# Delta phase: two gate-matrix operations move from GpSimd to the Vector engine, and the substitution runs closer behind the scan

A Trainium2 kernel in raw Bass, reviewed for correctness before it was run.

## The reference

~~~python
import math
import jax, jax.numpy as jnp
from jax import lax
import numpy as np
D_MODEL = 1024
BATCH = 1
SEQ = 1024
DEPTH = 2
CTX_LEN = 256
GRID_W = 64
N_MIXERS = 2
EPS = 1e-6
FN_EXPAND = 2
FN_WIDTH = FN_EXPAND * D_MODEL
FN_GROUPS = 8
FN_GROUP_DIM = FN_WIDTH // FN_GROUPS
DN_HEADS = 8
DN_DK = 128
DN_DV = 256
DN_QK_WIDTH = DN_HEADS * DN_DK
DN_V_WIDTH = DN_HEADS * DN_DV
DN_QKV_WIDTH = 2 * DN_QK_WIDTH + DN_V_WIDTH
DN_PROJ_WIDTH = DN_QKV_WIDTH + DN_V_WIDTH + 4 * DN_HEADS
DN_CONV = 3
DN_CHUNK = 64
N_FOURIER_LAYERS = (DEPTH + 1) // 2
N_DELTA_LAYERS = DEPTH // 2
kernel_name = "hybrid_fourier_gdn_prefix_backbone"
def rmsnorm(x, g):
    xf = x.astype(jnp.float32)
    y = xf * lax.rsqrt(jnp.mean(xf * xf, axis=-1, keepdims=True) + EPS)
    return (y * g.astype(jnp.float32)).astype(x.dtype)
def l2norm(x):
    return x * lax.rsqrt(jnp.sum(x * x, axis=-1, keepdims=True) + EPS)
def adaln(cond, w, b):
    m = jax.nn.silu(cond) @ w + b
    return jnp.split(m, 3, axis=-1)
def fourier_mix(h, w_in, w_grp, w_out):
    u, z = jnp.split(h @ w_in, 2, axis=-1)
    b_, l_ = u.shape[:2]
    u = u.reshape(b_, l_, FN_GROUPS, FN_GROUP_DIM).astype(jnp.float32)
    f = jnp.real(jnp.fft.fft2(u, axes=(1, 3), norm="ortho")).astype(h.dtype)
    f = jnp.einsum("blgc,gcd->blgd", f, w_grp).reshape(b_, l_, FN_WIDTH)
    return (f * jax.nn.silu(z)) @ w_out
def short_conv_silu(u, w, rows, cols):
    b_, l_, ch = u.shape
    y = lax.conv_general_dilated(
        u.reshape(b_, rows, cols, ch), w[:, :, None, :].astype(u.dtype),
        window_strides=(1, 1), padding="SAME",
        dimension_numbers=("NHWC", "HWIO", "NHWC"), feature_group_count=ch)
    return jax.nn.silu(y.reshape(b_, l_, ch))
def gated_delta_chunked(q, k, v, g, beta, s0, with_output):
    b_, h_, l_, dk = q.shape
    dv = v.shape[-1]
    c_ = DN_CHUNK
    n_ = l_ // c_
    q = q.reshape(b_, h_, n_, c_, dk)
    k = k.reshape(b_, h_, n_, c_, dk)
    v = v.reshape(b_, h_, n_, c_, dv)
    g = jnp.cumsum(g.reshape(b_, h_, n_, c_), axis=-1)
    beta = beta.reshape(b_, h_, n_, c_)
    lower = jnp.tril(jnp.ones((c_, c_), dtype=bool))
    strict = jnp.tril(jnp.ones((c_, c_), dtype=bool), -1)
    diff = g[..., :, None] - g[..., None, :]
    decay = jnp.where(lower, jnp.exp(jnp.where(lower, diff, 0.0)), 0.0)
    kb = k * beta[..., None]
    kk = jnp.einsum("bhnid,bhnjd->bhnij", kb, k)
    a_mat = jnp.eye(c_, dtype=q.dtype) + jnp.where(strict, kk * decay, 0.0)
    rhs = jnp.concatenate([v * beta[..., None], kb * jnp.exp(g)[..., None]], axis=-1)
    sol = lax.linalg.triangular_solve(a_mat, rhs, left_side=True, lower=True, unit_diagonal=True)
    u, w = sol[..., :dv], sol[..., dv:]
    g_last = g[..., -1]
    k_tail = k * jnp.exp(g_last[..., None] - g)[..., None]
    to_scan = lambda t: jnp.moveaxis(t, 2, 0)
    if with_output:
        qk = jnp.einsum("bhnid,bhnjd->bhnij", q, k) * decay
        q_head = q * jnp.exp(g)[..., None]
        xs = tuple(map(to_scan, (u, w, k_tail, g_last, q_head, qk)))
    else:
        xs = tuple(map(to_scan, (u, w, k_tail, g_last)))
    def step(state, xs_c):
        u_c, w_c, kt_c, gl_c = xs_c[:4]
        v_new = u_c - jnp.einsum("bhcd,bhde->bhce", w_c, state)
        s_next = state * jnp.exp(gl_c)[..., None, None] + jnp.einsum("bhcd,bhce->bhde", kt_c, v_new)
        if with_output:
            qh_c, qk_c = xs_c[4:]
            o = jnp.einsum("bhcd,bhde->bhce", qh_c, state) + jnp.einsum("bhij,bhje->bhie", qk_c, v_new)
            return s_next, o
        return s_next, None
    s_final, o = lax.scan(step, s0, xs)
    if with_output:
        o = jnp.moveaxis(o, 0, 2).reshape(b_, h_, l_, dv)
    return o, s_final
def delta_project(h, w_in, conv_w, a_log, dt_bias, rows, cols):
    b_, l_, _ = h.shape
    p = h @ w_in
    qkv, z, a, bb = jnp.split(p, [DN_QKV_WIDTH, DN_QKV_WIDTH + DN_V_WIDTH,
                                  DN_QKV_WIDTH + DN_V_WIDTH + 2 * DN_HEADS], axis=-1)
    qkv = short_conv_silu(qkv, conv_w, rows, cols).astype(jnp.float32)
    q, k, v = jnp.split(qkv, [DN_QK_WIDTH, 2 * DN_QK_WIDTH], axis=-1)
    q = l2norm(q.reshape(b_, l_, DN_HEADS, DN_DK)).transpose(0, 2, 1, 3) * (DN_DK ** -0.5)
    k = l2norm(k.reshape(b_, l_, DN_HEADS, DN_DK)).transpose(0, 2, 1, 3)
    v = v.reshape(b_, l_, DN_HEADS, DN_DV).transpose(0, 2, 1, 3)
    a = a.astype(jnp.float32).reshape(b_, l_, 2, DN_HEADS)
    bb = bb.astype(jnp.float32).reshape(b_, l_, 2, DN_HEADS)
    g = -jnp.exp(a_log.astype(jnp.float32)) * jax.nn.softplus(a + dt_bias.astype(jnp.float32))
    beta = jax.nn.sigmoid(bb)
    g = jnp.transpose(g, (2, 0, 3, 1))
    beta = jnp.transpose(beta, (2, 0, 3, 1))
    return q, k, v, z, g, beta
def delta_output(o, z, norm_g, w_out):
    b_, h_, l_, dv = o.shape
    o = o * lax.rsqrt(jnp.mean(o * o, axis=-1, keepdims=True) + EPS) * norm_g.astype(jnp.float32)
    o = o.transpose(0, 2, 1, 3).reshape(b_, l_, h_ * dv).astype(z.dtype)
    return (o * jax.nn.silu(z)) @ w_out
def delta_mix(h_lat, h_ctx, w_in, conv_w, a_log, dt_bias, norm_g, w_out, rows, ctx_output):
    b_ = h_lat.shape[0]
    ql, kl, vl, zl, gl, bl = delta_project(h_lat, w_in, conv_w, a_log, dt_bias, rows, GRID_W)
    qc, kc, vc, zc, gc, bc = delta_project(h_ctx, w_in, conv_w, a_log, dt_bias, 1, h_ctx.shape[1])
    s0 = jnp.zeros((b_, DN_HEADS, DN_DK, DN_DV), jnp.float32)
    o_lat = 0.0
    o_ctx = 0.0
    for d in range(2):
        f = (lambda t: jnp.flip(t, axis=2)) if d == 1 else (lambda t: t)
        oc, s_ctx = gated_delta_chunked(f(qc), f(kc), f(vc), f(gc[d]), f(bc[d]), s0, ctx_output)
        ol, _ = gated_delta_chunked(f(ql), f(kl), f(vl), f(gl[d]), f(bl[d]), s_ctx, True)
        o_lat = o_lat + f(ol)
        if ctx_output:
            o_ctx = o_ctx + f(oc)
    out_lat = delta_output(o_lat, zl, norm_g, w_out)
    out_ctx = delta_output(o_ctx, zc, norm_g, w_out) if ctx_output else None
    return out_lat, out_ctx
def setup_inputs(seed: int = 0) -> dict:
    key = jax.random.key(seed)
    ks = jax.random.split(key, 20)
    f32 = jnp.float32
    D = D_MODEL
    nrm = lambda k, shape, s: jax.random.normal(k, shape, f32) * s
    log_dt = jax.random.uniform(ks[15], (N_DELTA_LAYERS, 2, DN_HEADS), f32,
                                math.log(1e-3), math.log(1e-1))
    dt = jnp.exp(log_dt)
    return {
        "x": nrm(ks[0], (BATCH, SEQ, D), 1.0),
        "c": nrm(ks[1], (BATCH, D), 1.0),
        "ctx": nrm(ks[2], (BATCH, CTX_LEN, D), 1.0),
        "c_ctx": nrm(ks[3], (D,), 1.0),
        "mod_w": nrm(ks[4], (DEPTH, D, 3 * D), 0.5 * D ** -0.5),
        "mod_b": nrm(ks[5], (DEPTH, 3 * D), 0.01),
        "norm_g": 1.0 + nrm(ks[6], (DEPTH, D), 0.01),
        "final_g": 1.0 + nrm(ks[7], (D,), 0.01),
        "fn_w_in": nrm(ks[8], (N_FOURIER_LAYERS, D, 2 * FN_WIDTH), D ** -0.5),
        "fn_w_grp": nrm(ks[9], (N_FOURIER_LAYERS, FN_GROUPS, FN_GROUP_DIM, FN_GROUP_DIM), FN_GROUP_DIM ** -0.5),
        "fn_w_out": nrm(ks[10], (N_FOURIER_LAYERS, FN_WIDTH, D), FN_WIDTH ** -0.5),
        "dn_w_in": nrm(ks[11], (N_DELTA_LAYERS, D, DN_PROJ_WIDTH), D ** -0.5),
        "dn_conv": nrm(ks[12], (N_DELTA_LAYERS, DN_CONV, DN_CONV, DN_QKV_WIDTH), 1.0 / DN_CONV),
        "dn_a_log": jnp.log(jax.random.uniform(ks[13], (N_DELTA_LAYERS, 2, DN_HEADS), f32, 1.0, 16.0)),
        "dn_dt_bias": dt + jnp.log(-jnp.expm1(-dt)),
        "dn_norm_g": 1.0 + nrm(ks[14], (N_DELTA_LAYERS, DN_DV), 0.01),
        "dn_w_out": nrm(ks[16], (N_DELTA_LAYERS, DN_V_WIDTH, D), DN_V_WIDTH ** -0.5),
    }
def reference(x, c, ctx, c_ctx, mod_w, mod_b, norm_g, final_g, fn_w_in, fn_w_grp, fn_w_out,
              dn_w_in, dn_conv, dn_a_log, dn_dt_bias, dn_norm_g, dn_w_out):
    rows = x.shape[1] // GRID_W
    h_lat, h_ctx = x, ctx
    cond_lat = c[:, None, :]
    cond_ctx = c_ctx[None, None, :]
    for i in range(DEPTH):
        last = i == DEPTH - 1
        mixer = i % N_MIXERS
        j = i // N_MIXERS
        sh_l, sc_l, gt_l = adaln(cond_lat, mod_w[i], mod_b[i])
        n_lat = rmsnorm(h_lat, norm_g[i]) * (1.0 + sc_l) + sh_l
        need_ctx = (not last) or mixer == 1
        if need_ctx:
            sh_c, sc_c, gt_c = adaln(cond_ctx, mod_w[i], mod_b[i])
            n_ctx = rmsnorm(h_ctx, norm_g[i]) * (1.0 + sc_c) + sh_c
        if mixer == 0:
            out_lat = fourier_mix(n_lat, fn_w_in[j], fn_w_grp[j], fn_w_out[j])
            out_ctx = fourier_mix(n_ctx, fn_w_in[j], fn_w_grp[j], fn_w_out[j]) if not last else None
        else:
            out_lat, out_ctx = delta_mix(n_lat, n_ctx, dn_w_in[j], dn_conv[j], dn_a_log[j],
                                         dn_dt_bias[j], dn_norm_g[j], dn_w_out[j], rows,
                                         not last)
        h_lat = h_lat + gt_l * out_lat
        if not last:
            h_ctx = h_ctx + gt_c * out_ctx
    return rmsnorm(h_lat, final_g)
_drawn_inputs = setup_inputs
def setup_inputs(seed=0):
    import zlib
    import numpy as np
    out = dict(_drawn_inputs(seed))
    spreads = {}
    factors = {'ctx': 29.168,
     'c_ctx': 29.956,
     'mod_b': 5.865,
     'norm_g': 8.0,
     'final_g': 34.193,
     'dn_norm_g': 59.831}
    for name, (base, spread) in spreads.items():
        noise = np.random.default_rng([zlib.crc32(name.encode()), seed]).standard_normal(out[name].shape)
        drawn = base * np.exp(spread * noise) if base else spread * noise
        out[name] = __import__('jax').numpy.asarray(drawn.astype(out[name].dtype))
    for name, factor in factors.items():
        out[name] = (out[name] * factor).astype(out[name].dtype)
    return out
~~~

## The kernel before

This version passed the check below.

Parts that the change does not touch are left out, as marked.

~~~python
from contextlib import ExitStack
import numpy as np
import concourse.bass as bass
from concourse import mybir
F32 = mybir.dt.float32
I32 = mybir.dt.int32
F32R = mybir.dt.float32r
ACT = mybir.ActivationFunctionType
ALU = mybir.AluOpType
AXX = mybir.AxisListType.X
P = 128
D = 1024
KT = D // P
LAT, CTX = 1024, 256
TOK = LAT + CTX
NL, NC_ = LAT // P, CTX // P
NT = NL + NC_
HL, HC = LAT // 2, CTX // 2
GW = 64
GR = LAT // GW
EPS = 1e-6
FG, FD = 8, 256
FW = FG * FD
H, DK, DV = 8, 128, 256
BIG = -1.0e30
KB = 1024
def bcast(ap, shape):
    return ap.broadcast_to(shape)
class Core:
    def __init__(self, nc):
# ... lines 31 to 43 left out
        self.psum = nc.alloc_psum_tensor("psum", [P, 8 * 512], F32)
        dr = lambda n, s: nc.dram_tensor(n, s, F32, kind="Internal").ap()
# ... lines 46 to 52 left out
        self.v_d = dr("v_scr", (TOK, FW))
    def at(self, name, shape, kb, dt=F32):
        if name not in self.placed:
            self.placed[name] = self.nc.alloc_sbuf_tensor_at(name, shape, dt, offset=self.base + int(kb * KB))
        return self.placed[name]
def split_parts(eng, hi, lo, x, signal, value):
    eng.tensor_copy(hi, x).then_inc(signal, 1)
    eng.wait_ge(signal, value)
    return eng.tensor_tensor(lo, x, hi.bitcast(F32), ALU.subtract)
def product3(pe, out, w, x, start, stop):
    pe.matmul(out, w[0], x[0], start=start, stop=False)
    pe.matmul(out, w[0], x[1], start=False, stop=False)
    return pe.matmul(out, w[1], x[0], start=False, stop=stop)
def sems(nc, stack, kept=None):
    def sem(name):
        handle = stack.enter_context(nc.semaphore(name))
# ... lines 69 to 72 left out
COL_MODB, COL_G, COL_C, COL_CC, COL_DN = 0, 48, 64, 72, 80
# ... lines 74 to 79 left out
def input_phase(core, io):
# ... lines 81 to 103 left out
    NCH = 12
    with ExitStack() as st:
# ... lines 106 to 119 left out
        def _(sp):
            sp.dma_start(core.ident[:], io["ident"]).then_inc(id_in, 16)
            r = lambda a: a.rearrange("(n p) -> n p", p=P)
            for lo, src in ((COL_MODB, io["mod_b"].rearrange("l (n p) -> (l n) p", p=P)),
                            (COL_G, io["norm_g"].rearrange("l (n p) -> (l n) p", p=P)),
                            (COL_C, io["c"].rearrange("l (n p) -> (l n) p", p=P)),
                            (COL_CC, r(io["c_ctx"])),
                            (COL_DN, io["dn_norm_g"].rearrange("l (n p) -> (l n) p", p=P))):
                sp.dma_start(rows[lo:lo + src.shape[0], :], src).then_inc(rows_in, 16)
            xv = io["x"][0].rearrange("(n p) d -> p n d", p=P)
            sp.dma_start(xn[:, 0:4, :], xv[:, 0:4, :]).then_inc(x_in[0], 16)
# ... lines 131 to 178 left out
        def _(dve):
# ... lines 180 to 227 left out
            for k in range(KT):
                dve.wait_ge(nT_hi, k + 1)
                dve.tensor_tensor(nTl[:, k, :], nT[:, k, :], nTh[:, k, :].bitcast(F32), ALU.subtract)
            mod_chunks(8, 4)
        @block.gpsimd
        def _(pool):
            pool.wait_ge(fold_rdy, 1)
            pool.tensor_tensor(xm[:, 0:4, :], xn[:, 0:4, :], xm[:, 0:4, :], ALU.subtract).then_inc(odd_rdy, 1)
            pool.tensor_tensor(xm[:, 4, :], xn[:, 8, :], xm[:, 4, :], ALU.subtract).then_inc(odd_rdy, 1)
        @block.tensor
        def _(pe):
# ... lines 239 to 293 left out
def z_phase(core, io):
# ... lines 295 to 306 left out
    TILES = FW // P
    SET = [0, 1536]
    with ExitStack() as st:
# ... lines 310 to 335 left out
        def _(pe):
            with pe.Fori(0, TILES // 2) as i:
                for s in range(2):
                    pe.wait_ge(w_rdy, i * 2 + (s + 1))
                    pe.wait_ge(zs_rdy, i * 2 + (s + 1))
                    for lo, c in ((0, 512), (512, 512), (1024, 256)):
                        for k in range(KT):
                            last = product3(pe, psum[:, SET[s] + lo:SET[s] + lo + c], [q[:, k, :] for q in w[s]],
                                            [q[:, k, lo:lo + c] for q in n], k == 0, k == KT - 1)
                    last.then_inc(z_mm, 1)
                    pe.wait_ge(mz_in[s], i * 16 + 16)
# ... lines 347 to 369 left out
        def _(dve):
            dve.sem_inc(mz_rdy, 2)
            for k in range(KT):
                dve.tensor_copy(pqTh[:, k, :], pqT[:, k, :]).then_inc(pq_hi, 1)
                dve.wait_ge(pq_hi, k + 1)
                dve.tensor_tensor(pqTl[:, k, :], pqT[:, k, :], pqTh[:, k, :].bitcast(F32), ALU.subtract)
            with dve.Fori(0, TILES // 2) as i:
                for s in range(2):
# ... lines 378 to 387 left out
def fourier_phase(core, io):
# ... lines 389 to 404 left out
    PQ, EO, CW = 0, 1536, 3072
    LC = 1024 + 2 * HC
    with ExitStack() as st:
# ... lines 408 to 460 left out
        def _(pe):
# ... lines 462 to 471 left out
            def p_q(g, m):
                pe.wait_ge(w_rdy, g * 2 + (m + 1))
                pe.wait_ge(pq_rdy, g * 2 + (m + 1))
                for lo, n in ((0, 512), (512, 512), (1024, 256)):
                    for k in range(KT):
                        last = product3(pe, psum[:, PQ + lo:PQ + lo + n], [q[:, k, :] for q in w[m]],
                                        [q[:, k, lo:lo + n] for q in pqT], k == 0, k == KT - 1)
                last.then_inc(pq_mm, 1)
            def e_o(g, s, m):
# ... lines 481 to 483 left out
                pe.wait_ge(f_rdy, g * 2 + (m + 1))
                for t, off, lo, n in ((0, 0, 0, HL), (1, 512, HL, HL), (0, 1024, LAT, HC), (1, 1024 + HC, LAT + HC, HC),
                                      (0, LC, HL, 2), (0, LC + 2, LAT + HC, 2)):
                    for k in range(2):
                        last = product3(pe, psum[:, EO + off:EO + off + n], [q[:, t, k, m * P:(m + 1) * P] for q in csw[s]],
                                        [q[:, k, lo:lo + n] for q in pq[s]], k == 0, k == 1)
                last.then_inc(eo_mm, 1)
            def body(g, s, gi):
# ... lines 492 to 523 left out
        def _(dve):
            dve.sem_inc(f_rdy, 1)
            dve.sem_inc(y_rdy, 2)
            def low_part(x, parts):
                return dve.tensor_tensor(parts[1], x, parts[0].bitcast(F32), ALU.subtract)
            def out(g, m):
                dve.wait_ge(es_rdy, g * 2 + (m + 1))
                for o, lo, L in ((512, 0, LAT), (1024 + HC, HL, CTX)):
                    t0, h = (0 if L == LAT else LAT), L // 2
                    for op, dst in ((ALU.subtract, f[:, m, t0 + 1:t0 + h]), (ALU.add, f[:, m, t0 + L - 1:t0 + h:-1])):
                        last = dve.tensor_tensor(dst, es[:, m, lo + 1:lo + h], psum[:, EO + o + 1:EO + o + h], op)
                last.then_inc(f_rdy, 1)
                dve.wait_ge(f_rdy, g * 2 + (m + 2))
# ... lines 537 to 559 left out
def output_phase(core, io, layer):
# ... lines 561 to 585 left out
    with ExitStack() as st:
# ... lines 587 to 723 left out
        def _(pool):
            def body(n, s, i, c):
                pool.wait_ge(t_free, n + 3)
                pool.sem_inc(core.carried, 1)
                hi, lo = (q[:, :, bass.ts(n, P)] for q in n1)
                pool.tensor_copy(hi, nf[s][:]).then_inc(hi_rdy, 1)
                pool.wait_ge(hi_rdy, n + 1)
                pool.tensor_tensor(lo, nf[s][:], hi.bitcast(F32), ALU.subtract).then_inc(n1_rdy, 1)
            if not last_layer:
                pool.sem_inc(n1_rdy, 2)
                tiles_loop(pool, body)
def project_phase(core, io):
# ... lines 736 to 739 left out
    PADR, PADC = GR + 2, GW + 2
    NPAD = PADR * PADC + CTX + 2
# ... lines 742 to 761 left out
    QO, KO, VO, ZO, AO = 0, D, 2 * D, 2 * D + FW, 2 * D + 2 * FW
# ... lines 763 to 765 left out
    SET = [0, 1536]
    FULL, LATO = ((0, 512), (512, 512), (1024, 256)), ((0, 512), (512, 512))
    with ExitStack() as st:
# ... lines 769 to 785 left out
        T = {"q": 0, "k": 2, "qT": 5, "v0": 7, "kT": 10, "v1": 13}
        NB = 16
# ... lines 788 to 835 left out
        def _(pe):
            pe.wait_ge(misc_in, 64)
            pe.wait_ge(wab_hi, 2)
            for lo, n in FULL:
                for k in range(KT):
                    last = product3(pe, psum[0:32, lo:lo + n], [q[:, k, :] for q in wabs], [q[:, k, lo:lo + n] for q in n1],
                                    k == 0, k == KT - 1)
            last.then_inc(abT_mm, 1)
# ... lines 844 to 852 left out
            with pe.Fori(0, H) as hh:
                def product(j, groups):
                    pe.wait_ge(w_rdy, hh * 6 + (j + 1))
                    pe.wait_ge(evac, hh * 6 + (j + 1))
                    for lo, n in groups:
                        for k in range(KT):
                            last = product3(pe, psum[:, SET[j % 2] + lo:SET[j % 2] + lo + n],
                                            [q[:, k, :] for q in w[j % 2]], [q[:, k, lo:lo + n] for q in n1],
                                            k == 0, k == KT - 1)
                    last.then_inc(mm, 1)
# ... lines 863 to 893 left out
        def _(act):
# ... lines 895 to 906 left out
            with act.Fori(0, H) as hh:
# ... lines 908 to 930 left out
                act.wait_ge(taps_used, hh + 1)
                for j, lo in ((0, hh), (1, hh + 8), (2, hh * 2 + 16), (3, hh * 2 + 17)):
                    last = act.activation(cwh[:, j, :], cw[:, bass.ds(lo, 1), :].rearrange("p a n -> p (a n)"), ACT.Copy)
                last.then_inc(taps, 1)
                cm = lambda t: t[:].rearrange("p (t c) -> p t c", c=P)
# ... lines 936 to 976 left out
        def _(dve):
# ... lines 978 to 984 left out
            ga = psum[:, 0:320].rearrange("p (n c) -> p n c", c=32)
            dt = ab[:, 0, :].unsqueeze(1).broadcast_to([P, NT, 16])
            n = [0]
            def link(ins):
# ... lines 989 to 991 left out
            link(dve.tensor_copy(gw[3][:], ga[:, :, 16:32]))
            link(dve.tensor_tensor(gw[0][:], ga[:, :, 0:16], dt, ALU.add))
            link(dve.tensor_scalar(gw[1][:], gw[0][:], -1.0, None, ALU.mult))
            link(dve.tensor_tensor(gw[1][:], gw[1][:], gw[0][:], ALU.max))
# ... lines 996 to 1009 left out
            with dve.Fori(0, H) as hh:
                NV = 8 + 3 * 10
# ... lines 1012 to 1028 left out
                        if t < 8:
                            chain(last)
                        if j and t in (4, 5):
                            last = dve.scalar_tensor_tensor(ac, c[:, t - 3:t - 3 + CTX], tap(t), ac, ALU.mult, ALU.add)
                            chain(last)
                    return last
                def norm(j, x, tiles, scale):
                    nb = (tiles + 3) // 4
                    dve.wait_ge(sq_rdy, hh * 5 + (2 if j == 0 else 5))
                    dve.reduce_sum(ssq[:, j, 2, 0:tiles], sq[:, 0:tiles, :], AXX).then_inc(red, 1)
                    dve.wait_ge(red, hh * 4 + (2 * j + 1))
                    dve.tensor_scalar(ssq[:, j, 0, 0:tiles], ssq[:, j, 2, 0:tiles], EPS, 1.0 / scale ** 2, ALU.add, ALU.mult).then_inc(var, 1)
                    dve.wait_ge(std, hh * 2 + (j + 1))
                    dve.reciprocal(ssq[:, j, 2, 0:tiles], ssq[:, j, 1, 0:tiles]).then_inc(red, 1)
                    dve.wait_ge(red, hh * 4 + (2 * j + 2))
                    dve.wait_ge(tfree, hh * NB + (2 + T["qk"[j]] + nb))
                    dve.tensor_tensor(x[:], x[:], ssq[:, j, 2, 0:tiles].unsqueeze(2).broadcast_to([P, tiles, P]),
                                      ALU.mult).then_inc(nrm, 1)
                dve.wait_ge(taps, hh + 1)
                convolve(0).then_inc(conv, 1)
                convolve(1).then_inc(conv, 1)
                norm(0, qt, NL, DK ** -0.5)
                convolve(2).then_inc(conv, 1)
                norm(1, kt, NT, 1.0)
                convolve(3).then_inc(conv, 1)
                dve.wait_ge(conv, hh * 4 + 4)
                dve.sem_inc(taps_used, 1)
                assert at[0] == NV
class Steps:
    def __init__(self, names):
        self.names = names.split()
        self.n = len(self.names)
    def done(self, step, name):
        return step * self.n + (self.names.index(name) + 1)
NB = 32
TOP = (5, 6)
SUBST = " ".join(f"m{k} a{k}" for k in range(NB - 1))
PE_EV = Steps("gb gp kk0 kk1 kk2 kk3 " + " ".join(f"rp{r}" for r in range(NB // 2)) + " x5 d5 t5 x6 t6 "
              + " ".join(f"{w}{p}" for w in ("ks", "vn", "o", "su") for p in range(4)))
ACT_EV = Steps("eg el tl dt hi tt x5 x6 vn0 vn1 vn2 vn3")
DVE_EV = Steps("gps td gm na0 na1 na2 na3 pt lo " + SUBST + " tr tu5 tt5 tt6 "
               + " ".join(f"{w}{p}" for w in ("r", "oa", "su") for p in range(4)))
POOL_EV = Steps("gc gms db bc z qg kg kta")
def delta_phase(core, io):
    nc, psum, ident = core.nc, core.psum, core.ident
    o = core.at("o", [P, NL, FW], 0)
    per = lambda n, shape, kb, dt=F32: [core.at(f"{n}_{d}", shape, 64 + 60 * d + kb, dt) for d in range(2)]
    S = per("S", [P, H, DV], 0)
    kq = per("kq", [P, H, 2, P], 8)
    kk = per("kk", [P, H, P], 16)
    v = per("v", [P, H, DV], 20)
    T = per("T", [P, H, P], 28)
    TT = per("TT", [P, H, P], 32)
    X = per("X", [P, H, P], 36)
    nA = per("nA", [P, H, P], 40)
    DT = per("DT", [P, H, P], 44)
    EG = per("EG", [P, H, P], 48)
    QG = per("QG", [P, H, P], 52)
    R = per("R", [P, H, NB], 56)
    tmp = per("tmp", [P, H, NB], 57)
    ahi = per("ahi", [P, H, NB], 58, F32R)
    alo = per("alo", [P, H, NB], 59, F32R)
    U = core.at("U", [P, 2, P], 184)
    NM = core.at("NM", [P, 2, P], 185)
    lm = core.at("lm", [P, 2, 2, 64], 186, I32)
    sel = core.at("sel", [P, NB, P], 187, F32R)
    selst = core.at("selst", [P, NB, P], 0)
    eye = core.at("eye", [P, NB], 203)
    small = lambda n, k: [core.at(f"{n}_{d}", [P, H], 203.125 + (2 * k + d) / 32) for d in range(2)]
    gc, bc, nb, gps, td, tl, el = (small(n, k) for k, n in enumerate(("gc", "bc", "nb", "gps", "td", "tl", "el")))
    kT_v = core.kT_d.rearrange("h p (n t) -> n p h t", t=P)
    qT_v = core.qT_d.rearrange("h p (n t) -> n p h t", t=P)
    k_v = core.k_d.rearrange("(n p) (h c) -> n p h c", p=P, h=H)
    v_v = core.v_d.rearrange("(n p) (h c) -> n p h c", p=P, h=H)
    LAST = (P - 1, 0)
    b3 = lambda a: a[:].unsqueeze(2).broadcast_to([P, H, P])
    quad = [slice(NB * q, NB * (q + 1)) for q in range(4)]
    def half(t, l, which):
# ... lines 1107 to 1112 left out
    with ExitStack() as st:
# ... lines 1114 to 1116 left out
        pe_done = [sem("pe_fwd"), sem("pe_bwd")]
        act_done = [sem("act_fwd"), sem("act_bwd")]
        dve_done = [sem("dve_fwd"), sem("dve_bwd")]
        pool_done = [sem("pool_fwd"), sem("pool_bwd")]
        block = st.enter_context(nc.Block())
        def bank(d, b):
# ... lines 1123 to 1154 left out
        def _(sp):
# ... lines 1156 to 1159 left out
            def load_kq(a):
                if not a.first:
                    sp.wait_ge(pe_done[a.d], PE_EV.done(a.step - 1, "kk3"))
                    sp.wait_ge(pool_done[a.d], POOL_EV.done(a.step - 1, "kg"))
                sp.dma_start(kq[a.d][:, :, 0, :], kT_v[a.chunk]).then_inc(kT_in[a.d], 16)
                if a.lat:
# ... lines 1166 to 1180 left out
        def _(pe):
            def decays(a):
                d = a.d
                pe.wait_ge(pool_done[d], POOL_EV.done(a.step, "gc"))
                if not a.first:
                    pe.wait_ge(dve_done[d], DVE_EV.done(a.step - 1, "su3"))
                for h in range(H):
                    last = pe.matmul(bank(d, h // 4)[:, (h % 4) * P:(h % 4 + 1) * P],
                                     gc[d][:, h:h + 1].broadcast_to([P, P]), U[:, d, :], start=True, stop=True)
                last.then_inc(pe_done[d], 1)
                pe.matmul(bank(d, 2)[:, 0:H], U[:, d, :], gc[d][:], start=True, stop=True).then_inc(pe_done[d], 1)
            def products(a):
                d = a.d
                pe.wait_ge(kT_in[d], a.step * 16 + 16)
                if a.lat:
                    pe.wait_ge(qT_in[d], a.step * 16 - 16)
                pe.wait_ge(act_done[d], ACT_EV.done(a.step, "el"))
                for p in range(4):
                    for h in (2 * p, 2 * p + 1):
# ... lines 1200 to 1205 left out
                    last.then_inc(pe_done[d], 1)
            def replicate(a, r):
                d = a.d
                if r == 0:
                    pe.wait_ge(dve_done[d], DVE_EV.done(a.step, "lo"))
                if r >= 4:
                    pe.wait_ge(dve_done[d], DVE_EV.done(a.step, f"a{2 * (r - 4) + 1}"))
                for k in (2 * r, 2 * r + 1):
                    if k == NB - 1:
# ... lines 1215 to 1220 left out
            def double(a, l):
                d, xc = a.d, a.d
                if l == 5:
                    pe.wait_ge(dve_done[d], DVE_EV.done(a.step, "tr"))
                    pe.wait_ge(act_done[d], ACT_EV.done(a.step, "tt"))
                else:
                    pe.wait_ge(dve_done[d], DVE_EV.done(a.step, "tt5"))
                for h in range(H):
                    last = pe.matmul(packed(bank(d, 0), l)[:, h], nA[d][:, h, :], half(T[d], l, xc)[:, h], start=True, stop=True)
                last.then_inc(pe_done[d], 1)
                pe.wait_ge(act_done[d], ACT_EV.done(a.step, f"x{l}"))
                if l == 5:
                    for h in range(H):
# ... lines 1234 to 1238 left out
            def scan(a, n):
# ... lines 1240 to 1242 left out
                if n < 4:
                    if n == 0:
                        pe.wait_ge(pool_done[d], POOL_EV.done(a.step, "kg"))
                        pe.wait_ge(dve_done[d], DVE_EV.done(a.step, "tt6"))
                        if a.first:
                            pe.wait_ge(init_rdy, 1)
                    for h in heads:
                        last = pe.matmul(out(h), EG[d][:, h, :], S[d][:, h, :], start=True, stop=True)
                elif n < 8:
                    pe.wait_ge(dve_done[d], DVE_EV.done(a.step, f"r{p}"))
                    for h in heads:
                        last = pe.matmul(out(h), TT[d][:, h, :], v[d][:, h, :], start=True, stop=True)
                elif n < 12:
                    if not a.lat:
                        if p == 3:
                            pe.wait_ge(pe_done[d], PE_EV.done(a.step, "vn3"))
                            pe.sem_inc(pe_done[d], 4)
                        return
                    pe.wait_ge(pool_done[d], POOL_EV.done(a.step, "qg"))
                    pe.wait_ge(act_done[d], ACT_EV.done(a.step, f"vn{p}"))
                    for h in heads:
                        pe.matmul(out(h), QG[d][:, h, :], S[d][:, h, :], start=True, stop=False)
                        last = pe.matmul(out(h), DT[d][:, h, :], v[d][:, h, :], start=False, stop=True)
                else:
                    pe.wait_ge(pool_done[d], POOL_EV.done(a.step, "kta"))
                    if a.lat:
                        pe.wait_ge(dve_done[d], DVE_EV.done(a.step, f"oa{p}"))
                    else:
                        pe.wait_ge(act_done[d], ACT_EV.done(a.step, f"vn{p}"))
                    for h in heads:
                        last = pe.matmul(out(h), kk[d][:, h, :], v[d][:, h, :], start=True, stop=True)
                last.then_inc(pe_done[d], 1)
            def start(a):
                pe.wait_ge(tab_in, 64)
                pe.wait_ge(sel_rdy, 1)
                decays(a)
                products(a)
            def half_step(a, other, nxt):
                for t in range(20):
                    if t < 16 and other is not None:
                        scan(other, t)
                    if t >= 4:
                        replicate(a, t - 4)
                if nxt is not None:
                    decays(nxt)
                double(a, 5)
                if nxt is not None:
                    products(nxt)
                double(a, 6)
            def end(a):
                for t in range(16):
                    scan(a, t)
            all_halves(pe, half_step, start, end)
        @block.scalar
        def _(act):
            def decays(a):
                d = a.d
                gb = psum[:, 2048 * d:2048 * d + 1024].rearrange("p (h c) -> p h c", h=H)
                act.wait_ge(dve_done[d], DVE_EV.done(a.step, "gm"))
                act.activation(EG[d][:], gb, ACT.Exp).then_inc(act_done[d], 1)
                act.activation(el[d][:].unsqueeze(2), gb[:, :, LAST[d]:LAST[d] + 1], ACT.Exp).then_inc(act_done[d], 1)
                act.activation(tl[d][:], td[d][:], ACT.Exp).then_inc(act_done[d], 1)
                act.wait_ge(pool_done[d], POOL_EV.done(a.step, "gms"))
                act.activation(DT[d][:], nA[d][:], ACT.Exp).then_inc(act_done[d], 1)
            def high_parts(a):
                d = a.d
                act.wait_ge(dve_done[d], DVE_EV.done(a.step, "na3"))
                for q in quad:
                    last = act.activation(ahi[d][q], nA[d][q, :, q], ACT.Copy)
                last.then_inc(act_done[d], 1)
            def to_TT(a):
                d = a.d
                act.wait_ge(dve_done[d], DVE_EV.done(a.step, f"a{NB - 2}"))
                act.wait_ge(pool_done[d], POOL_EV.done(a.step, "z"))
                for q in quad:
                    last = act.activation(TT[d][q, :, q], R[d][q], ACT.Copy)
                last.then_inc(act_done[d], 1)
            def x_out(a, l):
                d = a.d
                act.wait_ge(pe_done[d], PE_EV.done(a.step, f"x{l}"))
                act.activation(half(X[d], l, d), packed(bank(d, 0), l), ACT.Copy).then_inc(act_done[d], 1)
            def v_new(a, p):
                d = a.d
                act.wait_ge(pe_done[d], PE_EV.done(a.step, f"vn{p}"))
                for h in (2 * p, 2 * p + 1):
                    last = act.activation(v[d][:, h, :], head2(d, p)[:, h % 2, :], ACT.Copy, scale=bc[d][:, h:h + 1])
                last.then_inc(act_done[d], 1)
            def half_step(a, other, nxt):
                high_parts(a)
                if other is not None:
                    for p in range(4):
                        v_new(other, p)
                to_TT(a)
                if nxt is not None:
                    decays(nxt)
                x_out(a, 5)
                x_out(a, 6)
            def end(a):
                for p in range(4):
                    v_new(a, p)
            act.wait_ge(tab_in, 64)
            act.activation(sel[:], selst[:], ACT.Copy).then_inc(sel_rdy, 1)
            act.wait_ge(init_rdy, 1)
            all_halves(act, half_step, decays, end)
        @block.vector
        def _(dve):
            for d in (0, 1):
                dve.memset(X[d][:], 0.0)
                dve.memset(S[d][:], 0.0)
            dve.wait_ge(sel_rdy, 1)
            dve.memset(o[:], 0.0).then_inc(init_rdy, 1)
            dve.wait_ge(init_rdy, 1)
            dve.wait_ge(nm_rdy, 1)
            def decays(a):
                d, sig = a.d, dve_done[a.d]
                gb = psum[:, 2048 * d:2048 * d + 1024].rearrange("p (h c) -> p h c", h=H)
                dve.wait_ge(pe_done[d], PE_EV.done(a.step, "gp"))
                dve.tensor_copy(gps[d][:], bank(d, 2)[:, 0:H]).then_inc(sig, 1)
                dve.wait_ge(sig, DVE_EV.done(a.step, "gps"))
                dve.tensor_tensor(td[d][:], gb[:, :, LAST[d]], gps[d][:], ALU.subtract).then_inc(sig, 1)
                dve.tensor_tensor(nA[d][:], gb, NM[:, d, :].unsqueeze(1).broadcast_to([P, H, P]), ALU.add).then_inc(sig, 1)
            def products(a):
                d, sig = a.d, dve_done[a.d]
                dve.wait_ge(pool_done[d], POOL_EV.done(a.step, "db"))
                for p in range(4):
                    dve.wait_ge(pe_done[d], PE_EV.done(a.step, f"kk{p}"))
                    hs = slice(2 * p, 2 * p + 2)
                    dve.tensor_tensor(nA[d][:, hs, :], head2(d, p)[:, :, 0:P], nA[d][:, hs, :], ALU.mult).then_inc(sig, 1)
                    if a.lat:
                        last = dve.tensor_tensor(DT[d][:, hs, :], head2(d, p)[:, :, P:2 * P], DT[d][:, hs, :], ALU.mult)
                if a.lat:
                    last.then_inc(sig, 1)
                else:
                    dve.wait_ge(sig, DVE_EV.done(a.step, "na3"))
                    dve.sem_inc(sig, 1)
            def low_parts(a):
                d = a.d
                dve.wait_ge(act_done[d], ACT_EV.done(a.step, "hi"))
                for q in quad:
                    last = dve.tensor_tensor(alo[d][q], nA[d][q, :, q], ahi[d][q].bitcast(F32), ALU.subtract)
                last.then_inc(dve_done[d], 1)
            def substitute(a, r):
                d, sig = a.d, dve_done[a.d]
                dve.wait_ge(pe_done[d], PE_EV.done(a.step, f"rp{r}"))
                for k in (2 * r, 2 * r + 1):
                    if k == NB - 1:
                        continue
                    if k:
                        dve.wait_ge(sig, DVE_EV.done(a.step, f"a{k - 1}"))
                    else:
                        dve.wait_ge(pool_done[d], POOL_EV.done(a.step, "z"))
                    j = k if d == 0 else NB - 1 - k
                    i = slice(j + 1, NB) if d == 0 else slice(0, j)
                    n = NB - 1 - k
                    row = head2(d, r % 4)[:, k % 2, :].rearrange("p (h i) -> p h i", h=H)[:, :, i]
                    dve.tensor_tensor(tmp[d][:, :, 0:n], row, R[d][:, :, j:j + 1].broadcast_to([P, H, n]), ALU.mult).then_inc(sig, 1)
                    dve.wait_ge(sig, DVE_EV.done(a.step, f"m{k}"))
                    dve.tensor_tensor(R[d][:, :, i], R[d][:, :, i], tmp[d][:, :, 0:n], ALU.add).then_inc(sig, 1)
            def to_T(a):
                d, sig = a.d, dve_done[a.d]
                dve.wait_ge(sig, DVE_EV.done(a.step, f"a{NB - 2}"))
                for q in quad:
                    last = dve.transpose(T[d][q, :, q], R[d][q])
                last.then_inc(sig, 1)
            def merge(a, l):
                d, sig = a.d, dve_done[a.d]
                xc, tc = d, 1 - d
                if l == 5:
                    dve.wait_ge(pe_done[d], PE_EV.done(a.step, "d5"))
                    dve.sem_inc(core.carried, 1)
                    dve.copy_predicated(half(T[d], l, xc), mask(l, 1 - d), packed(bank(d, 1), l)).then_inc(sig, 1)
                dve.wait_ge(pe_done[d], PE_EV.done(a.step, f"t{l}"))
                dve.sem_inc(core.carried, 1)
                dve.copy_predicated(half(TT[d], l, tc), mask(l, d), packed(bank(d, 2), l)).then_inc(sig, 1)
            def scan(a, n):
                d, p, sig = a.d, n % 4, dve_done[a.d]
                hs = slice(2 * p, 2 * p + 2)
                if n < 4:
                    if n == 0:
                        dve.wait_ge(v_in[d], a.step * 16 + 16)
                    dve.wait_ge(pe_done[d], PE_EV.done(a.step, f"ks{p}"))
                    dve.tensor_tensor(v[d][:, hs, :], v[d][:, hs, :], head2(d, p), ALU.subtract).then_inc(sig, 1)
                elif 8 <= n < 12:
                    if a.lat:
                        dve.wait_ge(pe_done[d], PE_EV.done(a.step, f"o{p}"))
                        oc = o[:, bass.ds(a.chunk, 1), 512 * p:512 * p + 512].rearrange("p a c -> p (a c)")
                        dve.tensor_tensor(oc, oc, bank(d, p), ALU.add).then_inc(sig, 1)
                    elif p == 3:
                        dve.wait_ge(sig, DVE_EV.done(a.step, "r3"))
                        dve.sem_inc(sig, 4)
                elif n >= 12:
                    dve.wait_ge(pe_done[d], PE_EV.done(a.step, f"su{p}"))
                    if n == 12:
                        dve.wait_ge(act_done[d], ACT_EV.done(a.step, "el"))
                    for h in (2 * p, 2 * p + 1):
                        last = dve.scalar_tensor_tensor(S[d][:, h, :], S[d][:, h, :], el[d][:, h:h + 1],
                                                        head2(d, p)[:, h % 2, :], ALU.mult, ALU.add)
                    last.then_inc(sig, 1)
            def start(a):
                decays(a)
                products(a)
            def half_step(a, other, nxt):
                for t in range(20):
                    if t < 16 and other is not None:
                        scan(other, t)
                    if t == 3:
                        low_parts(a)
                    if t >= 4:
                        substitute(a, t - 4)
                to_T(a)
                if nxt is not None:
                    decays(nxt)
                merge(a, 5)
                if nxt is not None:
                    products(nxt)
                merge(a, 6)
            def end(a):
                for t in range(16):
                    scan(a, t)
            all_halves(dve, half_step, start, end)
        @block.gpsimd
        def _(pool):
            pool.wait_ge(tab_in, 64)
            pool.tensor_scalar(NM[:], U[:], -1.0, -BIG, ALU.add, ALU.mult).then_inc(nm_rdy, 1)
            def chunk_cols(a, dst, src):
                return pool.tensor_copy(dst[a.d][:], src[:, bass.ds(a.chunk, 1), 8 * a.d:8 * a.d + 8].rearrange("p a h -> p (a h)"))
            def decays(a):
                d, sig = a.d, pool_done[a.d]
                if not a.first:
                    pool.wait_ge(pe_done[d], PE_EV.done(a.step - 1, "gp"))
                chunk_cols(a, gc, core.gtok)
                chunk_cols(a, nb, core.nbeta).then_inc(sig, 1)
                pool.wait_ge(dve_done[d], DVE_EV.done(a.step, "gm"))
                pool.tensor_tensor(nA[d][:], nA[d][:], b3(gps[d]), ALU.subtract).then_inc(sig, 1)
                pool.wait_ge(act_done[d], ACT_EV.done(a.step, "dt"))
                pool.tensor_tensor(nA[d][:], DT[d][:], b3(nb[d]), ALU.mult).then_inc(sig, 1)
            def half_step(a, other, nxt):
                d, sig = a.d, pool_done[a.d]
                if not a.first:
                    pool.wait_ge(pe_done[d], PE_EV.done(a.step - 1, "su3"))
                chunk_cols(a, bc, core.beta).then_inc(sig, 1)
                pool.memset(T[d][:], 0.0)
                pool.memset(TT[d][:], 0.0)
                pool.tensor_copy(R[d][:], eye[:].unsqueeze(1).broadcast_to([P, H, NB])).then_inc(sig, 1)
                pool.wait_ge(kT_in[d], a.step * 16 + 16)
                if a.lat:
                    pool.wait_ge(qT_in[d], a.step * 16 - 16)
                    pool.tensor_tensor(QG[d][:], kq[d][:, :, 1, :], EG[d][:], ALU.mult).then_inc(sig, 1)
                    pool.wait_ge(sig, POOL_EV.done(a.step, "qg"))
                else:
                    pool.wait_ge(sig, POOL_EV.done(a.step, "z"))
                    pool.sem_inc(sig, 1)
                pool.tensor_tensor(EG[d][:], kq[d][:, :, 0, :], EG[d][:], ALU.mult).then_inc(sig, 1)
                pool.wait_ge(k_in[d], a.step * 16 + 16)
                pool.tensor_tensor(kk[d][:], kk[d][:], b3(tl[d]), ALU.mult).then_inc(sig, 1)
                if nxt is not None:
                    decays(nxt)
            all_halves(pool, half_step, decays, lambda a: None)
def gate_phase(core, io):
    nc, psum, ident = core.nc, core.psum, core.ident
    o = core.at("o", [P, NL, FW], 0)
    zt = [core.at(f"zt{s}", [P, LAT], 192 + 4 * s) for s in range(2)]
    sq = [core.at(f"sq_g{s}", [P, FW], 64 + 8 * s) for s in range(2)]
    mg = [core.at(f"mg{q}", [P, KT, 256], 80 + 8 * q) for q in range(4)]
    y = core.at("y2", [P, 16, LAT], 64)
    wo = core.at("wo_last", [P, 16, D], 128)
    st_ = core.at("st_g", [P, 3, NL * H], 200)
    cols = core.cols
    z_v = core.z_d.rearrange("(n p) t -> n p t", p=P)
    mod_v = io["mod_w"][1].rearrange("(k p) (n c) -> n p k c", p=P, c=256)
    w_v = io["dn_w_out"][0].rearrange("(c p) d -> p c d", p=P)
    with ExitStack() as st:
        sem = sems(nc, st)
        z_in = [sem("zt_in0"), sem("zt_in1")]
        mg_in, mg_mm, wo_in = [sem(f"mg_in{q}") for q in range(4)], sem("mg_mm"), sem("wo_last_in")
        sq_rdy, red, std, rstd, on = sem("sqg_rdy"), sem("red_g"), sem("std_g"), sem("rstd_g"), sem("on_rdy")
        t_mm, y_rdy = sem("tg_mm"), sem("yg_rdy")
        block = st.enter_context(nc.Block())
        NCT = 16
# ... lines 1522 to 1585 left out
def tables():
# ... lines 1587 to 1593 left out
    t["alt_row"] = np.concatenate([np.tile(alt, 4) / LAT ** 0.5, alt / CTX ** 0.5])[None]
# ... lines 1595 to 1611 left out
def program(nc, io):
    with ExitStack() as st:
        core = Core(nc)
        core.carried = st.enter_context(nc.semaphore("carried"))
# ... lines 1616 to 1623 left out
INPUTS = ("x", "c", "ctx", "c_ctx", "mod_w", "mod_b", "norm_g", "final_g", "fn_w_in", "fn_w_grp", "fn_w_out",
          "dn_w_in", "dn_conv", "dn_a_log", "dn_dt_bias", "dn_norm_g", "dn_w_out")
def kernel(**inputs):
# ... lines 1627 to 1634 left out
    io = {n: nc.dram_tensor(f"in_{n}", a.shape, mybir.dt.from_np(a.dtype), kind="ExternalInput").ap() for n, a in arrays.items()}
    io["out"] = nc.dram_tensor("out", (1, LAT, D), F32, kind="ExternalOutput").ap()
# ... lines 1637 to 1640 left out
~~~

## The change

The subtraction of `gps` from the masked decay matrix and the multiplication by `nb` leave the GpSimd stream and run on the Vector engine, next to the operations that produce and consume `nA`. This shortens the chain that crosses engines between `gm` and `na0`, and leaves GpSimd in each step only the copies, memsets and key or query scalings. The event lists `DVE_EV` and `POOL_EV` follow the move. A constant `LAG = 2` replaces the fixed offset of 4, so the 16 replicate/substitute rounds start two slots earlier within the other direction's scan.

~~~diff
--- before.py
+++ after.py
@@ -1059,17 +1059,18 @@
         self.names = names.split()
         self.n = len(self.names)
     def done(self, step, name):
         return step * self.n + (self.names.index(name) + 1)
+LAG = 2
 NB = 32
 TOP = (5, 6)
 SUBST = " ".join(f"m{k} a{k}" for k in range(NB - 1))
 PE_EV = Steps("gb gp kk0 kk1 kk2 kk3 " + " ".join(f"rp{r}" for r in range(NB // 2)) + " x5 d5 t5 x6 t6 "
               + " ".join(f"{w}{p}" for w in ("ks", "vn", "o", "su") for p in range(4)))
 ACT_EV = Steps("eg el tl dt hi tt x5 x6 vn0 vn1 vn2 vn3")
-DVE_EV = Steps("gps td gm na0 na1 na2 na3 pt lo " + SUBST + " tr tu5 tt5 tt6 "
+DVE_EV = Steps("gps td gm gms db na0 na1 na2 na3 pt lo " + SUBST + " tr tu5 tt5 tt6 "
                + " ".join(f"{w}{p}" for w in ("r", "oa", "su") for p in range(4)))
-POOL_EV = Steps("gc gms db bc z qg kg kta")
+POOL_EV = Steps("gc bc z qg kg kta")
 def delta_phase(core, io):
     nc, psum, ident = core.nc, core.psum, core.ident
     o = core.at("o", [P, NL, FW], 0)
     per = lambda n, shape, kb, dt=F32: [core.at(f"{n}_{d}", shape, 64 + 60 * d + kb, dt) for d in range(2)]
@@ -1277,13 +1278,13 @@
                 pe.wait_ge(sel_rdy, 1)
                 decays(a)
                 products(a)
             def half_step(a, other, nxt):
-                for t in range(20):
+                for t in range(16 + LAG):
                     if t < 16 and other is not None:
                         scan(other, t)
-                    if t >= 4:
-                        replicate(a, t - 4)
+                    if t >= LAG:
+                        replicate(a, t - LAG)
                 if nxt is not None:
                     decays(nxt)
                 double(a, 5)
                 if nxt is not None:
@@ -1301,9 +1302,9 @@
                 act.wait_ge(dve_done[d], DVE_EV.done(a.step, "gm"))
                 act.activation(EG[d][:], gb, ACT.Exp).then_inc(act_done[d], 1)
                 act.activation(el[d][:].unsqueeze(2), gb[:, :, LAST[d]:LAST[d] + 1], ACT.Exp).then_inc(act_done[d], 1)
                 act.activation(tl[d][:], td[d][:], ACT.Exp).then_inc(act_done[d], 1)
-                act.wait_ge(pool_done[d], POOL_EV.done(a.step, "gms"))
+                act.wait_ge(dve_done[d], DVE_EV.done(a.step, "gms"))
                 act.activation(DT[d][:], nA[d][:], ACT.Exp).then_inc(act_done[d], 1)
             def high_parts(a):
                 d = a.d
                 act.wait_ge(dve_done[d], DVE_EV.done(a.step, "na3"))
@@ -1360,11 +1361,16 @@
                 dve.tensor_copy(gps[d][:], bank(d, 2)[:, 0:H]).then_inc(sig, 1)
                 dve.wait_ge(sig, DVE_EV.done(a.step, "gps"))
                 dve.tensor_tensor(td[d][:], gb[:, :, LAST[d]], gps[d][:], ALU.subtract).then_inc(sig, 1)
                 dve.tensor_tensor(nA[d][:], gb, NM[:, d, :].unsqueeze(1).broadcast_to([P, H, P]), ALU.add).then_inc(sig, 1)
+                dve.wait_ge(sig, DVE_EV.done(a.step, "gm"))
+                dve.tensor_tensor(nA[d][:], nA[d][:], b3(gps[d]), ALU.subtract).then_inc(sig, 1)
+                dve.wait_ge(pool_done[d], POOL_EV.done(a.step, "gc"))
+                dve.wait_ge(act_done[d], ACT_EV.done(a.step, "dt"))
+                dve.tensor_tensor(nA[d][:], DT[d][:], b3(nb[d]), ALU.mult).then_inc(sig, 1)
             def products(a):
                 d, sig = a.d, dve_done[a.d]
-                dve.wait_ge(pool_done[d], POOL_EV.done(a.step, "db"))
+                dve.wait_ge(sig, DVE_EV.done(a.step, "db"))
                 for p in range(4):
                     dve.wait_ge(pe_done[d], PE_EV.done(a.step, f"kk{p}"))
                     hs = slice(2 * p, 2 * p + 2)
                     dve.tensor_tensor(nA[d][:, hs, :], head2(d, p)[:, :, 0:P], nA[d][:, hs, :], ALU.mult).then_inc(sig, 1)
@@ -1441,15 +1447,15 @@
             def start(a):
                 decays(a)
                 products(a)
             def half_step(a, other, nxt):
-                for t in range(20):
+                for t in range(16 + LAG):
                     if t < 16 and other is not None:
                         scan(other, t)
-                    if t == 3:
+                    if t == LAG - 1:
                         low_parts(a)
-                    if t >= 4:
-                        substitute(a, t - 4)
+                    if t >= LAG:
+                        substitute(a, t - LAG)
                 to_T(a)
                 if nxt is not None:
                     decays(nxt)
                 merge(a, 5)
@@ -1471,20 +1477,17 @@
                 if not a.first:
                     pool.wait_ge(pe_done[d], PE_EV.done(a.step - 1, "gp"))
                 chunk_cols(a, gc, core.gtok)
                 chunk_cols(a, nb, core.nbeta).then_inc(sig, 1)
-                pool.wait_ge(dve_done[d], DVE_EV.done(a.step, "gm"))
-                pool.tensor_tensor(nA[d][:], nA[d][:], b3(gps[d]), ALU.subtract).then_inc(sig, 1)
-                pool.wait_ge(act_done[d], ACT_EV.done(a.step, "dt"))
-                pool.tensor_tensor(nA[d][:], DT[d][:], b3(nb[d]), ALU.mult).then_inc(sig, 1)
             def half_step(a, other, nxt):
                 d, sig = a.d, pool_done[a.d]
                 if not a.first:
                     pool.wait_ge(pe_done[d], PE_EV.done(a.step - 1, "su3"))
                 chunk_cols(a, bc, core.beta).then_inc(sig, 1)
                 pool.memset(T[d][:], 0.0)
                 pool.memset(TT[d][:], 0.0)
                 pool.tensor_copy(R[d][:], eye[:].unsqueeze(1).broadcast_to([P, H, NB])).then_inc(sig, 1)
+                pool.wait_ge(act_done[d], ACT_EV.done(a.step, "dt"))
                 pool.wait_ge(kT_in[d], a.step * 16 + 16)
                 if a.lat:
                     pool.wait_ge(qT_in[d], a.step * 16 - 16)
                     pool.tensor_tensor(QG[d][:], kq[d][:, :, 1, :], EG[d][:], ALU.mult).then_inc(sig, 1)
~~~

## The check

The check is the build for the chip, then a run in the instruction-level simulator with its race detector on. The run must end, and the outputs must be finite and agree with the reference within bounds. The ways it can end:

A. it passes
B. a data race: two accesses to the same memory (SBUF, PSUM or DRAM) that nothing orders, a PSUM bank conflict among them
C. a semaphore race: a wait that different increments can meet, or an increment or clear that is not ordered with a wait and can change what the wait sees
D. deadlock or hang: instructions wait on each other for ever, whether the build finds the cycle, the simulator stops, or the run times out
E. NaN or inf turns up in an output or on the way
F. wrong values: finite, but they differ from the reference by more than the check allows
G. a read of memory that was never written or still holds another tile's data, or an access out of bounds
H. the build refuses the kernel: no space, an operand or instruction that the hardware rules do not allow, or a check of the builder such as low-precision accumulation
I. the chip stops the program with an error

## The review, before the run

**Event counts.** `dve_done[d]` is incremented only by the Vector engine. Its order for one direction is gps, td, gm, gms, db, na0..na3, pt, lo, SUBST, tr, tu5, tt5, tt6, then r, oa, su. That matches the new `DVE_EV`, which goes from 87 to 89 events per step, or 890 over ten steps. GpSimd emits gc, bc, z, qg, kg, kta, which matches the six-entry `POOL_EV`. Waits go by name, and every visible use of "gms" and "db" now names the Vector list. The context branches still add the skipped events (`sem_inc(sig, 1)`, `sem_inc(sig, 4)`) after a wait for the preceding one.

**nA.** `gm` writes it, and `gms` rewrites it after `wait_ge(sig, ... "gm")`. ACT reads it for `DT` after `"gms"`. `db` overwrites it only after `act_done ... "dt"`, and `products` waits for `"db"`. The next step's `gm` waits for PE's `gp`, which PE issues after its last `double` read of `nA`.

**nb, the place that deserves the least trust.** GpSimd used to write and read it; now GpSimd writes and the Vector engine reads.
- Read after write: `pool_done ... "gc"` sits on the `nb` copy itself.
- Write after read: GpSimd's `decays` for A(s+1) waits only for PE `gp` of A(s), which precedes the Vector read in `db` of A(s). That wait is not enough alone.
- GpSimd first runs `half_step(B(s))`, which holds the new `pool.wait_ge(act_done[d], ... "dt")`. ACT issues dt of B(s) after `high_parts(A(s))`, which waited for `"na3"` of A(s), later than `db`. The chain closes, and the mirrored direction closes the same way.

**EG and tl on GpSimd.** The old `db` wait on ACT's dt also protected these reads. The inserted dt wait stands before QG, EG and kk are computed, and eg and tl precede dt on ACT.

**bc, T, TT, R.** These writes now precede the dt wait. They still follow PE `su3` of the previous step. PE had by then observed `tt`, `tr`, `tt6` and every `vn`, so all earlier readers are finished. `z` still gates the Vector and ACT writes.

**gps, td, DT, el.** `gps` is now local to the Vector engine. ACT reads `td` before dt, which the Vector engine has observed before it rewrites `td`. The PE reads of `DT` precede `gp`.

**LAG = 2, PSUM.** `scan` uses the four banks of the other direction; `replicate` uses those of `a.d`. rp0..rp3 wait for `lo`, after the last reads of the kk products. From r = 4, the wait for `a{2(r-4)+1}` frees bank r % 4. `range(18)` gives r = 0..15.

**LAG = 2, deadlock.**
- PE at t=2 issues ks2, then rp0, which waits for `lo`. The Vector engine issues `lo` at t=1 after r1, which needs only ks1.
- PE at t=6 waits for r2 and a1, both from the Vector engine's t=2.
- PE at t=8 waits for ACT vn0 and for a5. The Vector engine reaches a5 at t=4 with rp2 from PE's t=4.
- PE at t=12 waits for oa0, issued at the Vector engine's t=8 ahead of `substitute(6)`. rp10 waits for a13, also t=8.
- The final rp14 and rp15 wait for substitutions at t=12 and t=13, after su0 and su1, which PE issued in those slots.

**Tail deadlock.** The Vector `decays(nxt)` now waits for ACT dt. ACT needs `a30` and z of `a`, then `gm` and `gms`. None needs `merge(a, 5)`, and PE issues `decays(nxt)` before `double(a, 5)`. `gc` of `nxt` follows GpSimd work whose inputs are already loadable. No cycle appears.

**Operands and numerics.** Both new `tensor_tensor` calls take [128, 8, 128] SBUF operands with a stride-0 broadcast and start at partition 0. The operations and their order are unchanged in fp32, including the -1e30 mask before `Exp`.

**Residual risk.** Helper and load code outside the excerpt could depend on a removed event or on GpSimd's former later timing.

A 89%, B 4%, C 1%, D 3%, E 0.5%, F 1%, G 0.5%, H 1%, I 0%.

Forecast: A

## The result

The version passed the check.

## An earlier try

An earlier version of this change read memory that it had not written, or went out of bounds:

~~~text
RuntimeError: Attempt to read data for sbuf tensor EG_0_4728 (id: 125) accessed memory that's potentially conflicting with
  - wo_2709 (line 56, 
~~~

From that version to this one:

~~~diff
--- before.py
+++ after.py
@@ -1480,18 +1480,19 @@
                 chunk_cols(a, nb, core.nbeta).then_inc(sig, 1)
             def half_step(a, other, nxt):
                 d, sig = a.d, pool_done[a.d]
                 if not a.first:
                     pool.wait_ge(pe_done[d], PE_EV.done(a.step - 1, "su3"))
                 chunk_cols(a, bc, core.beta).then_inc(sig, 1)
                 pool.memset(T[d][:], 0.0)
                 pool.memset(TT[d][:], 0.0)
                 pool.tensor_copy(R[d][:], eye[:].unsqueeze(1).broadcast_to([P, H, NB])).then_inc(sig, 1)
+                pool.wait_ge(act_done[d], ACT_EV.done(a.step, "dt"))
                 pool.wait_ge(kT_in[d], a.step * 16 + 16)
                 if a.lat:
                     pool.wait_ge(qT_in[d], a.step * 16 - 16)
                     pool.tensor_tensor(QG[d][:], kq[d][:, :, 1, :], EG[d][:], ALU.mult).then_inc(sig, 1)
                     pool.wait_ge(sig, POOL_EV.done(a.step, "qg"))
                 else:
                     pool.wait_ge(sig, POOL_EV.done(a.step, "z"))
                     pool.sem_inc(sig, 1)
                 pool.tensor_tensor(EG[d][:], kq[d][:, :, 0, :], EG[d][:], ALU.mult).then_inc(sig, 1)
~~~

## Which parts matter

Each of these was run through the same check:

- the change without its part at lines 1281 to 1305 (from `for t in range(20):`) of the kernel before: was refused by the build ("ValueError: 'gms' is not in list /   line 1347, in _: all_halves(act, half_step, decays, end) /   line 1136, in all_halves: start(c(0, 0))")
- the change without its part at lines 1364 to 1366 (from `def products(a):`) of the kernel before: was refused by the build ("ValueError: 'db' is not in list /   line 1136, in all_halves: start(c(0, 0)) /   line 1444, in start: products(a)")
- the change without its part at lines 1475 to 1487 (from `pool.wait_ge(dve_done[d], DVE_EV.done(a.step, "gm"))`) of the kernel before: failed with a data race ("RaceCondition: Single-core race (core 0) / READ(nA_0_4724) without proper synchronization with prior op WRITE(nA_0_4724) which is DVE instruction #713, but this READ is only synchronized with DVE instructions through #712. / Prior Instruction I-6927 : DVE TensorTensor wait:S[dve_fwd]>=3 out=[dt.float32@nA_0_4724_set:[[1024, 128], [1, 1024]]] in=[dt.float32@nA_0_4724_set:[[1024, 128], [1, 1024]], dt.float32@gps_0_4752_set:[[8, 128], [1, 8], [0, 128]]] op=AluOpType.subtract  update:S[dve_fwd]++1")

## Why

**EG and tl on GpSimd.** This is the place that the earlier try decides. ACT writes `EG[d]` and `tl[d]`, then issues dt. GpSimd reads `EG[d]` for QG and kg, and `tl[d]` for `kk`.

Before the change, GpSimd's `decays` waited `ACT_EV.done(a.step, "dt")` to compute db. That wait stood earlier in its stream than the `half_step` of the same step, so it covered these reads too. Moving db to the Vector engine took the wait away. The earlier try lacked any replacement and stopped at a read of `EG_0_4728` whose bytes were "potentially conflicting with" `wo_2709`. That fits a GpSimd read before ACT had written EG.

The passing version adds `pool.wait_ge(act_done[d], ACT_EV.done(a.step, "dt"))` before the first use of EG. ACT issues eg, el, tl and dt in that order, so one wait covers both tensors.

**nA.** One engine now performs gm, gms and db. `dve.wait_ge(sig, DVE_EV.done(a.step, "gm"))` orders the first rewrite. ACT reads nA for dt after `"gms"`, and the Vector engine waits for dt before db overwrites nA.

With the old GpSimd lines left in and the new dt wait left out, the detector reported a read of `nA_0_4724` unordered with the Vector subtract. That subtract carries `wait:S[dve_fwd]>=3`, which is gm as third event of step 0. With no wait between them, the two engines' updates of `nA` race.

**nb.** GpSimd writes it, and db reads it after `POOL_EV.done(a.step, "gc")`. The reverse direction is read from code, with the alternation of halves inferred because `all_halves` is left out.
- The rewrite for A(s+1) follows GpSimd's `half_step` of B(s).
- Where B(s) is not the first step, its wait for PE's `su3` of B(s-1) already helps. PE issues that after it has waited for `lo` of A(s), which is later than db.
- On the first step no `su3` wait exists. The dt wait of B(0) then supplies the order, because ACT issues that dt after `high_parts`, which waits for `na3`.

Without the dt wait, `nb` also looks exposed on the first step. The earlier try stopped at EG, so this was not run separately.

**Event names.** `DVE_EV` gains gms and db exactly where the Vector stream signals them, and `POOL_EV` loses them. A stale name is refused at build: the left-out runs gave `'gms' is not in list` and `'db' is not in list`. A name listed in the wrong position would raise no such error; it would shift the counts. That was not run.

**LAG = 2.** The test `r >= 4` and the value `a{2 * (r - 4) + 1}` concern the four reused PSUM banks, not the lag, and they stay unchanged. PE's round r is issued at t = r + 2. From r = 4, the event it needs comes from the Vector engine's t = r - 2, four slots earlier.

`low_parts` moves to t = 1, before the first `substitute` and before PE's rp0 needs `lo`. A LAG of 0 would make `t == LAG - 1` never true, so `lo` would never be signalled and PE would wait at rp0; not run.

**Tail.** In code order the Vector engine issues gms, then waits for dt. ACT waits for gms, then issues dt. ACT's `x_out(a, 5)` and the Vector `merge(a, 5)` both come afterwards, so neither can hold up this exchange.

**Not settled.** No run isolates LAG, since its left-out part also held the ACT wait. No run drops the Vector engine's gc or dt wait alone. The earlier try's message is cut short and names no loop trip.

## On a chip

The pass does not show that the change saves time. The Trainium skill's page "SBUF — State Buffer" says a Vector instruction with two SBUF inputs contends with a GpSimd instruction that reads SBUF, and the later one blocks fully; both moved operations have two SBUF inputs while GpSimd may be reading. No chip run or timing is shown.

## The review in hindsight

The forecast was right. The step that decided it was "The old `db` wait on ACT's dt also protected these reads. The inserted dt wait stands before QG, EG and kk are computed". The earlier try, which lacked that line, failed on EG.

The runs do not bear out the ranking of risk. The review put least trust in `nb` and gave EG two sentences, yet EG is where the earlier version broke; no run tested `nb` by itself.

The `nb` argument was also coarser than the code allows. The review called the `gp` wait "not enough alone" and relied on dt for every step. On later steps the `su3` wait at the top of `half_step` already gives an order, because PE waits for `lo` before it issues `su3`. Only the first step, where `if not a.first` skips that wait, depends on dt. The conclusion stands.

## What to carry to other kernels

When an operation moves to another engine, list every wait that leaves the old engine's stream with it, and find each later access on that engine that relied on it. Here a wait placed for `DT` also guarded `EG` and `tl`, and losing it made the read of EG fail. Check that the old copy of the work is gone as well, since keeping both raced on `nA`. Looking events up by name catches, at build, a removed name that a wait still uses; it does not catch a missing wait, and the earlier try was built and failed in the run.
